# A change to a kernel

A Trainium2 kernel in Tile. Each change is traced through the code before it is run; then its result is given, and at the end why.

## The inputs

From the reference program:

~~~python
D_MODEL = 1024
BATCH = 1
SEQ = 256
DEPTH = 1
D_RNN = 1024
RNN_HEADS = 16
RNN_HEAD_DIM = D_RNN // RNN_HEADS
CONV_WIDTH = 4
LRU_C = 8.0
D_SG = 1024
SG_GROUPS = 8
SG_GROUP_DIM = D_SG // SG_GROUPS
SG_CHUNK = 128
N_EXPERTS = 32
TOP_K = 4
D_EXPERT = 1024
SWIGLU_LIMIT = 7.0
SWIGLU_ALPHA = 1.702
MOE_BLOCK = 256
EPS = 1e-6
N_MOD = 6
IN_SPLITS = (D_RNN, 2 * D_RNN, 2 * D_RNN + D_SG, 2 * D_RNN + 2 * D_SG, 2 * D_RNN + 2 * D_SG + D_MODEL)
D_IN = 2 * D_RNN + 2 * D_SG + 2 * D_MODEL
kernel_name = "hybrid_rglru_gmlp_moe_adaln"
_first_inputs = setup_inputs
_narrow_inputs = setup_inputs
~~~

The reference program's inputs, by name, type and shape:

~~~text
x: float32 [1, 256, 1024]
c: float32 [1, 1024]
ada_w: float32 [1, 1024, 6144]
ada_b: float32 [1, 6144]
norm1_g: float32 [1, 1024]
w_in: float32 [1, 1024, 6144]
conv_w: float32 [1, 4, 1024]
conv_b: float32 [1, 1024]
lru_wa: float32 [1, 16, 64, 64]
lru_ba: float32 [1, 1024]
lru_wx: float32 [1, 16, 64, 64]
lru_bx: float32 [1, 1024]
lru_lam: float32 [1, 1024]
sg_ln_g: float32 [1, 1024]
sg_ln_b: float32 [1, 1024]
sg_ws: float32 [1, 8, 128, 128]
sg_bs: float32 [1, 8, 128]
w_br_rnn: float32 [1, 1024, 1024]
w_br_sg: float32 [1, 1024, 1024]
w_out: float32 [1, 1024, 1024]
norm2_g: float32 [1, 1024]
w_router: float32 [1, 1024, 32]
b_router: float32 [1, 32]
w_gu: float32 [1, 32, 1024, 2048]
b_gu: float32 [1, 32, 2048]
w_down: float32 [1, 32, 1024, 1024]
b_down: float32 [1, 32, 1024]
final_g: float32 [1024]
~~~

## The kernel

This version passes the check below. Parts that the changes do not touch are left out, as marked.

~~~python
from contextlib import ExitStack
import concourse.bass as bass
import concourse.tile as tile
from concourse import mybir
from concourse._compat import with_exitstack
F32 = mybir.dt.float32
F32R = mybir.dt.float32r
I32 = mybir.dt.int32
AF = mybir.ActivationFunctionType
OP = mybir.AluOpType
PSUM = bass.MemoryType.PSUM
D = 1024
S = 256
TB = S // 128
KB = D // 128
E = 32
EPS = 1e-6
NS = 20
NH = 6
BIG = 3.0e38
LIMIT = 7.0
ALPHA = 1.702
ADA_STEPS = {6, 8, 9, 10, 11, 12, 13, 14, 15, 16, 17, 18, 19, 20, 21, 22}
LO_POOL = {0, 1, 2, 3, 6, 9, 12, 20, 23, 26, 28}
C_C, C_AB, C_G1, C_CW, C_CB, C_BA, C_BX, C_LAM = 0, 8, 56, 64, 96, 104, 112, 120
N_COLS = 128
R_LNG, R_LNB, R_BS, R_G2, R_FG = 0, 1, 2, 3, 4
@with_exitstack
def layer(ctx: ExitStack, tc: tile.TileContext, x, cols, rows, ada_w, ada_b, w_in, lru_wa, lru_wx,
          sg_ws, w_br_rnn, w_br_sg, w_out, w_router, b_router, w_gu, b_gu, w_down, b_down, out):
    nc = tc.nc
    sb = ctx.enter_context(tc.tile_pool(name="sb", bufs=1))
    pp = ctx.enter_context(tc.tile_pool(name="pp", bufs=1, space=PSUM))
    ctx.enter_context(tc.manual_schedule())
    slots = ctx.enter_context(tc.tile_pool(name="slots", bufs=NS))
    halves = ctx.enter_context(tc.tile_pool(name="halves", bufs=NH))
    B = [pp.tile([128, 512], F32, name=f"bank{i}") for i in range(8)]
    def t(shape, name, dt=F32):
        return sb.tile(shape, dt, name=name)
    stream, at, where, left, waiting, R = [], [0], {}, [NS], [], {}
    def want(key, src, shape):
        stream.append((key, src, shape))
    def new(name, dt=F32):
        assert left[0] > 0, name
        left[0] -= 1
        return slots.tile([128, 2048], dt, name=name, tag="slot")
    def pump():
        while at[0] < len(stream) and left[0]:
            key, src, (a, b) = stream[at[0]]
            at[0] += 1
            w = where[key] = new("_".join(str(k) for k in key))
            nc.sync.dma_start(view(w, a, a * b), src)
    def give():
        left[0] += 1
        if waiting:
            n, dt = waiting.pop(0)
            R[n] = new(n, dt)
        pump()
    def secure(*names, dt=F32):
        for n in names:
            if left[0]:
                R[n] = new(n, dt)
            else:
                waiting.append((n, dt))
    def view(w, a, n=2048):
        return w[:, :n].rearrange("p (a b) -> p a b", a=a)
    def blocks(w, k0, k1, c0, c1):
        return w[k0 * 128:k1 * 128, c0:c1].rearrange("(k p) c -> p k c", p=128)
    for p in range(4):
        for part in range(2):
# ... lines 71 to 87 left out
    for i, (g, h, src, shp) in enumerate(late):
# ... lines 89 to 96 left out
    for e in range(E):
        for k in range(KB):
            want(("gu", e, k), blocks(w_gu[e], k, k + 1, 0, 2 * D), (1, 2048))
        for k in range(4):
            want(("dn", e, k), blocks(w_down[e], 2 * k, 2 * k + 2, 0, D), (2, 1024))
    xv = view(new("x"), TB)
    nc.sync.dma_start(xv, x.rearrange("(t p) d -> p t d", p=128))
    colt = t([128, N_COLS], "colt")
    nc.scalar.dma_start(colt, cols)
    secure("xh", "wab", "ws", "acc")
    secure("hh", "hl", dt=F32R)
    pump()
    ident = t([128, 128], "ident")
    ones = t([128, 128], "ones")
    lt = t([128, 128], "lt")
    iota = t([128, 128], "iota")
    eps = t([128, 1], "eps")
    nc.vector.memset(ones, 1.0)
    nc.vector.memset(eps, EPS)
    nc.gpsimd.affine_select(ident, ones, pattern=[[-1, 128]], compare_op=OP.is_equal, fill=0.0,
                            base=0, channel_multiplier=1)
    nc.gpsimd.affine_select(lt, ones, pattern=[[1, 128]], compare_op=OP.is_gt, fill=0.0,
                            base=0, channel_multiplier=-1)
    nc.gpsimd.iota(iota, pattern=[[1, 128]], base=0, channel_multiplier=0, allow_small_or_imprecise_dtypes=True)
    tmp = [t([128, 512], f"tmp{i}") for i in range(7)]
    gt2h = t([128, 512], "gt2h")
    wsn = [tmp[4 + h].rearrange("p (g s) -> p g s", g=4) for h in range(2)]
    wsT = R["ws"][:, 1024:].rearrange("p (g t) -> p g t", g=8)
    wab = view(R["wab"], 16)
    nc.gpsimd.memset(R["wab"], 0.0)
    cs = t([128, 8], "cs")
    nc.scalar.activation(cs, colt[:, C_C:C_C + 8], AF.Tanh, scale=0.5)
    nc.vector.scalar_tensor_tensor(cs, cs, 1.0, colt[:, C_C:C_C + 8], op0=OP.add, op1=OP.mult)
    nc.vector.tensor_scalar(cs, cs, 0.5, None, op0=OP.mult)
    st = t([128, 8], "st")
    xh = view(R["xh"], TB)
    for b in range(TB):
        nc.scalar.activation(xh[:, b], xv[:, b], AF.Square, accum_out=st[:, b:b + 1])
    nc.scalar.activation(st[:, 2:4], st[:, 0:2], AF.Sqrt, bias=eps, scale=1.0 / D)
    nc.vector.reciprocal(st[:, 4:6], st[:, 2:4])
    for b in range(TB):
        nc.vector.tensor_scalar(xh[:, b], xv[:, b], st[:, 4 + b:5 + b], None, op0=OP.mult)
    for h in range(2):
        nc.scalar.dma_start(wsn[h], sg_ws[4 * h:4 * h + 4].rearrange("g t s -> t g s"))
    for a, w in enumerate((lru_wa, lru_wx)):
        wr_ = w.rearrange("(c h) i j -> h i c j", h=2)
        for h in range(2):
            nc.scalar.dma_start(wab[h * 64:(h + 1) * 64, a * 8:(a + 1) * 8, h * 64:(h + 1) * 64], wr_[h])
    lam = colt[:, C_LAM:C_LAM + 8]
    sp = t([128, 4, 8], "sp")
    sp2 = t([128, 8], "sp2")
    nc.vector.tensor_scalar(sp[:, 0], lam, -1.0, None, op0=OP.mult)
    nc.vector.tensor_tensor(sp[:, 1], sp[:, 0], lam, op=OP.min)
    nc.scalar.activation(sp[:, 1], sp[:, 1], AF.Exp)
    nc.vector.tensor_scalar(sp[:, 2], sp[:, 1], 2.0, None, op0=OP.add)
    nc.vector.reciprocal(sp[:, 2], sp[:, 2])
    nc.vector.tensor_tensor(sp[:, 1], sp[:, 1], sp[:, 2], op=OP.mult)
    nc.vector.tensor_tensor(sp[:, 2], sp[:, 1], sp[:, 1], op=OP.mult)
    nc.vector.tensor_scalar(sp[:, 3], sp[:, 2], 1.0 / 17, 1.0 / 15, op0=OP.mult, op1=OP.add)
    for k in (13, 11, 9, 7, 5, 3, 1):
        nc.vector.tensor_tensor(sp[:, 3], sp[:, 3], sp[:, 2], op=OP.mult)
        nc.vector.tensor_scalar(sp[:, 3], sp[:, 3], 1.0 / k, None, op0=OP.add)
    nc.vector.tensor_tensor(sp[:, 3], sp[:, 3], sp[:, 1], op=OP.mult)
    nc.vector.tensor_scalar(sp[:, 0], sp[:, 0], 0.0, None, op0=OP.max)
    nc.vector.scalar_tensor_tensor(sp2, sp[:, 3], 2.0, sp[:, 0], op0=OP.mult, op1=OP.add)
    nc.vector.tensor_scalar(sp2, sp2, 2.0, None, op0=OP.mult)
    hb = t([128, 16], "hb")
    nc.vector.tensor_scalar(hb, colt[:, C_BA:C_BA + 16], 0.5, None, op0=OP.mult)
    ab = t([128, 2, 8], "ab")
    nc.vector.tensor_copy(ab[:, 0], colt[:, C_AB:C_AB + 8])
    nc.vector.tensor_scalar(ab[:, 1], colt[:, C_AB + 8:C_AB + 16], 1.0, None, op0=OP.add)
    parts = {}
    def split(u):
        i, h = divmod(u, 2)
        w = where["w", i][:, h * 1024:(h + 1) * 1024]
        hi = halves.tile([128, 1024], F32R, name=f"hi{u}", tag="half")
        lo = halves.tile([128, 1024], F32R, name=f"lo{u}", tag="half")
        parts[u] = hi, lo
        nc.scalar.activation(hi, w, AF.Copy)
        (nc.gpsimd if i in LO_POOL else nc.vector).tensor_tensor(lo, w, hi.bitcast(F32), op=OP.subtract)
        if h:
            give()
    def mm(o, a, b, start, stop):
        nc.tensor.matmul(o, a, b, start=start, stop=stop, skip_group_check=True)
    def half(u):
        nk, n = chunks[u // 2][2]
        wh, wl = (w.rearrange("p (k n) -> p k n", n=n) for w in parts.pop(u))
        return nk // 2, n, wh, wl
    def mm_t(u, banks, k0, first, last, a_hi, a_lo):
        nk, n, wh, wl = half(u)
        for k in range(nk):
            kk = k0 + k
            for nb in range(n // 128):
                o = banks[nb // 2][:, (nb % 2) * 256:(nb % 2) * 256 + 256]
                c = slice(nb * 128, nb * 128 + 128)
                mm(o, wh[:, k, c], a_hi[:, kk], first and k == 0 and nb % 2 == 0, False)
                mm(o, wh[:, k, c], a_lo[:, kk], False, False)
                mm(o, wl[:, k, c], a_hi[:, kk], False, last and k == nk - 1)
# ... lines 195 to 207 left out
    def transposes(p):
        for k in range(2):
            for b in range(TB):
                kb = 2 * p + k
                nc.tensor.transpose(B[4 + p % 2][:, k * 256 + b * 128:k * 256 + b * 128 + 128],
                                    xh[:, b, kb * 128:(kb + 1) * 128], ident)
    g1 = t([128, 2, 8], "g1")
    def ada1(p):
        acc = tmp[p % 2]
        for part in range(2):
            a = acc[:, part * 256:(part + 1) * 256]
            v = view(where["a1", p, part], 8)
            nc.vector.tensor_scalar(a, v[:, 0], cs[:, 0:1], None, op0=OP.mult)
            for kb in range(1, 8):
                nc.vector.scalar_tensor_tensor(a, v[:, kb], cs[:, kb:kb + 1], a, op0=OP.mult, op1=OP.add)
            give()
        for j in range(4):
            mm(B[6][:, 4 * p + j:4 * p + j + 1], acc[:, j * 128:(j + 1) * 128], ones[:, 0:1], True, True)
        ps = B[6][:, 4 * p:4 * p + 4].rearrange("p (a k) -> p a k", a=2)
        k2 = slice(2 * p, 2 * p + 2)
        nc.vector.tensor_tensor(g1[:, :, k2], ps, ab[:, :, k2], op=OP.add)
        nc.vector.tensor_tensor(g1[:, 1, k2], g1[:, 1, k2], colt[:, C_G1 + 2 * p:C_G1 + 2 * p + 2], op=OP.mult)
        for k in range(2):
            kb = 2 * p + k
            hf = tmp[2 + k][:, :256]
            nc.vector.tensor_scalar(hf, B[4 + p % 2][:, k * 256:(k + 1) * 256], g1[:, 1, kb:kb + 1],
                                    g1[:, 0, kb:kb + 1], op0=OP.mult, op1=OP.add)
            nc.scalar.activation(hh[:, kb], hf, AF.Copy)
            nc.vector.tensor_tensor(hl[:, kb], hf, hh[:, kb].bitcast(F32), op=OP.subtract)
# ... lines 237 to 250 left out
    bsb = R["ws"][:, :1024]
    brb = t([128, E], "brb")
    def spatial_weights():
        for h in range(2):
            for g in range(4):
                nc.gpsimd.affine_select(wsn[h][:, g], wsn[h][:, g], pattern=[[-1, 128]], compare_op=OP.is_ge,
                                        fill=0.0, base=0, channel_multiplier=1)
                nc.tensor.transpose(B[6 + h][:, g * 128:g * 128 + 128], wsn[h][:, g], ident)
            nc.scalar.activation(R["ws"][:, 1024 + h * 512:1536 + h * 512], B[6 + h], AF.Copy)
    def spread_row(r, dst):
        for h in range(2):
            stg = tmp[5 + h][0:1, :]
            nc.gpsimd.dma_start(stg, rows[r:r + 1, h * 512:(h + 1) * 512])
            nc.gpsimd.partition_broadcast(dst[:, h * 512:(h + 1) * 512], stg)
    def rows_1():
        spread_row(R_BS, bsb)
        nc.gpsimd.dma_start(tmp[6][0:1, :E], b_router)
        nc.gpsimd.partition_broadcast(brb, tmp[6][0:1, :E])
    def rows_2():
        spread_row(R_LNG, R["ln"][:, :1024])
        spread_row(R_LNB, R["ln"][:, 1024:])
    def rows_3():
        spread_row(R_G2, R["v2"][:, :1024])
    def ada2_init(part):
        acc = R["acc"]
        nc.gpsimd.memset(acc, 0.0)
        nc.gpsimd.dma_start(acc[0:1], ada_b[:, 2048 * (1 + part):2048 * (2 + part)])
    def ada2(n):
        nc.vector.scalar_tensor_tensor(R["acc"], where["a2", n], cs[:, n % 8:n % 8 + 1], R["acc"],
                                       op0=OP.mult, op1=OP.add)
        give()
    def ada2_spread(part):
        acc = R["acc"]
        if not part:
            gt1b, sh2b = R["v1"][:, :1024], R["v1"][:, 1024:]
        g2s = R["v2"][:, :1024]
        for j in range(4):
# ... lines 288 to 294 left out
            elif j < 2:
                nc.vector.scalar_tensor_tensor(g2s[:, c], bk, 1.0, g2s[:, c], op0=OP.add, op1=OP.mult)
            else:
                h = slice((j - 2) * 64, (j - 2) * 64 + 64)
                nc.scalar.activation(gt2h[h], bk[h], AF.Copy)
    def conv(cb):
        z = B[cb // 2][:, (cb % 2) * 256:(cb % 2) * 256 + 256]
        xc = view(R["xc"], 8)[:, cb]
        cw = [colt[:, C_CW + w * 8 + cb:C_CW + w * 8 + cb + 1] for w in range(4)]
        nc.scalar.activation(xc, z, AF.Identity, bias=colt[:, C_CB + cb:C_CB + cb + 1], scale=cw[3])
        for d in (1, 2, 3):
            nc.vector.scalar_tensor_tensor(xc[:, d:], z[:, :S - d], cw[3 - d], xc[:, d:], op0=OP.mult, op1=OP.add)
    def gates(cb):
        bk = B[6 + cb % 2]
        xc = view(R["xc"], 8)[:, cb]
# ... lines 310 to 317 left out
    def gates_ew(q):
        th, ti, d = tmp[2 * (q % 2)], tmp[2 * (q % 2) + 1], tmp[4]
        c = slice(q * 512, (q + 1) * 512)
        a, p, xc = R["a"][:, c], R["p"][:, c], R["xc"][:, c]
        nc.vector.tensor_scalar(d, th, 1.0, None, op0=OP.add)
        nc.vector.reciprocal(d, d)
        nc.vector.scalar_tensor_tensor(d, th, 2.0, d, op0=OP.mult, op1=OP.mult)
        nc.vector.tensor_scalar(a, d, -1.0, 1.0, op0=OP.mult, op1=OP.add)
        nc.vector.scalar_tensor_tensor(p, d, 2.0, d, op0=OP.subtract, op1=OP.mult)
        nc.vector.scalar_tensor_tensor(xc, ti, 1.0, xc, op0=OP.add, op1=OP.mult)
    def rnn_sqrt():
        p = R["p"]
        nc.scalar.activation(p, p, AF.Sqrt, scale=-0.25)
    def rnn_scan(q):
        c = slice(q * 512, (q + 1) * 512)
        p, xc = R["p"][:, c], R["xc"][:, c]
        nc.gpsimd.tensor_tensor(xc, p, xc, op=OP.mult)
        for j in range(2):
            cc = slice(q * 512 + j * 256, q * 512 + j * 256 + 256)
            nc.vector.tensor_tensor_scan(R["p"][:, cc], R["a"][:, cc], R["xc"][:, cc], 0.0,
                                         op0=OP.mult, op1=OP.add)
    def part_of(hi, lo, c, v):
        nc.scalar.activation(hi[:, c], v, AF.Copy)
        nc.vector.tensor_tensor(lo[:, c], v, hi[:, c].bitcast(F32), op=OP.subtract)
    def rnn_y(q):
        c = slice(q * 512, (q + 1) * 512)
        h, g = R["p"][:, c], R["gg"][:, c]
        nc.vector.tensor_tensor(g, h, g, op=OP.mult)
        part_of(R["yh"], R["yl"], c, g)
    def act_t(nm, hf, banks, f, scale=1.0):
        for j in range(2):
            c = slice(hf * 1024 + j * 512, hf * 1024 + j * 512 + 512)
            nc.scalar.activation(R[nm][:, c], banks[j], f, scale=scale)
# ... lines 351 to 353 left out
    def gelu_v(hf, banks):
        v = view(R["v"], TB)
        for b in range(TB):
            c = slice(hf * 512, (hf + 1) * 512)
            nc.scalar.activation(v[:, b, c], banks[b], AF.Gelu_apprx_tanh)
            nc.vector.bn_stats(bst[:, b, hf], v[:, b, c])
    def ln_sqrt():
        for b in range(TB):
            nc.vector.bn_aggr(mv[:, b], bst[:, b])
        nc.scalar.activation(rs, mv[:, :, 1], AF.Sqrt, bias=eps)
# ... lines 364 to 374 left out
        bk = B[6 + q % 2]
# ... lines 376 to 389 left out
    def sg_split(q):
        c = slice(q * 512, (q + 1) * 512)
        part_of(R["sh"], R["sl"], c, R["u"][:, c])
    def merge_r(hf, banks):
        for j in range(2):
            c = slice(hf * 1024 + j * 512, hf * 1024 + j * 512 + 512)
            nc.vector.scalar_tensor_tensor(R["gr"][:, c], R["gr"][:, c], 1.0, banks[j],
                                           op0=OP.add, op1=OP.mult)
    def merge_s(hf, banks):
        for j in range(2):
            c = slice(hf * 1024 + j * 512, hf * 1024 + j * 512 + 512)
            m, s_ = R["gr"][:, c], R["gs"][:, c]
            nc.vector.scalar_tensor_tensor(s_, s_, 1.0, banks[j], op0=OP.add, op1=OP.mult)
            nc.vector.tensor_tensor(m, m, s_, op=OP.add)
            part_of(R["hh"], R["hl"], c, m)
    pairs = [(B[4], B[5]), (B[0], B[1]), (B[2], B[3])]
    bo = {g: pairs[i % 3] for i, g in enumerate(groups + ["bra", "brb", "bsa", "bsb"])}
    obanks = [B[2], B[3], B[4], B[5]]
    after = {}
    def at_step(i, *fs):
        after.setdefault(i, []).extend(fs)
    def L(f, *a, **k):
        return lambda: f(*a, **k)
    def drop(*names):
        for n in names:
            R.pop(n)
            give()
    GE = AF.Gelu_apprx_tanh
    at_step(3, *[L(conv, cb) for cb in range(4)], spatial_weights, L(secure, "a", "p"), L(drop, "xh"),
            L(ada2_init, 0))
    at_step(4, *[L(conv, cb) for cb in range(4, 8)], rows_1)
    at_step(5, L(act_t, "gg", 0, bo["ga"], GE), L(gates, 0), L(gates, 1))
    at_step(6, L(gates, 2), L(gates, 3), L(gates_ew, 0), L(secure, "v"))
    at_step(7, L(act_t, "gg", 1, bo["gb"], GE), L(gates, 4), L(gates, 5), L(gates_ew, 1), L(secure, "ln"))
    at_step(8, L(gates, 6), L(gates, 7), L(gates_ew, 2), L(drop, "wab"))
# ... lines 425 to 436 left out
    at_step(21, L(act_t, "gs", 0, bo["gsa"], AF.Tanh, 0.5), L(sg_split, 3), L(drop, "u"))
    at_step(23, L(act_t, "gs", 1, bo["gsb"], AF.Tanh, 0.5))
    at_step(25, L(merge_r, 0, bo["bra"]))
    at_step(27, L(merge_r, 1, bo["brb"]), L(secure, "h2"), L(drop, "yh", "yl"))
    at_step(29, L(merge_s, 0, bo["bsa"]))
    at_step(31, L(merge_s, 1, bo["bsb"]), L(secure, "h2T"), L(drop, "sh", "sl", "gr", "gs"))
    ada_end = sorted(ada_at)
    at_step(ada_end[7], L(ada2_spread, 0), L(ada2_init, 1))
    at_step(ada_end[15], L(ada2_spread, 1), L(drop, "acc"))
    def product(u):
        i, j = divmod(u, 2)
# ... lines 448 to 471 left out
        for f in after.get(i, ()):
            f()
    gt1b, sh2b, g2s = R["v1"][:, :1024], R["v1"][:, 1024:], R["v2"][:, :1024]
    wr = tmp[6][:, :KB * E].rearrange("p (k e) -> p k e", k=KB)
    nc.scalar.dma_start(wr, w_router.rearrange("(k p) e -> p k e", p=128))
    h2 = view(R["h2"], TB)
    h2T = view(R["h2T"], 8)
    tbk = [B[0], B[1], B[6], B[7]]
    for b in range(TB):
# ... lines 481 to 499 left out
    for r in range(2):
        for j in range(4):
            mm(B[2][32 * j:32 * j + 32, :S], wr[:, 4 * r + j], h2T[:, 4 * r + j], r == 0, r == 1)
    part = tmp[4][:, :S]
    fold = tmp[5][:, :E]
    nc.vector.tensor_tensor(fold, ident[:, 0:32], ident[:, 32:64], op=OP.add)
    nc.vector.tensor_tensor(fold, fold, ident[:, 64:96], op=OP.add)
    nc.vector.tensor_tensor(fold, fold, ident[:, 96:128], op=OP.add)
    nc.vector.tensor_copy(part, B[2][:, :S])
    for b in range(TB):
        mm(B[3][:, b * E:(b + 1) * E], part[:, b * 128:(b + 1) * 128], fold, True, True)
# ... lines 511 to 537 left out
    selr = selt.rearrange("p (b n) -> p b n", b=TB)
    def select(q):
        for b in range(TB):
            nc.vector.tensor_tensor(sel[:, b], iota[:, None, :].to_broadcast([128, 2, 128]),
                                    posm[:, b, 2 * q:2 * q + 2, None].to_broadcast([128, 2, 128]), op=OP.is_equal)
    h2h, h2l = view(R["hh"], TB), view(R["hl"], TB)
    XT = [[halves.tile([128, 4, 256], F32, name=f"xt{q}{h}", tag="half") for h in range(2)] for q in range(2)]
    def gather(q, j, bk):
        for d in range(2):
            c = slice((2 * j + d) * 128, (2 * j + d) * 128 + 128)
            n = 0
            for b in range(TB):
                for hp in (h2h, h2l):
                    mm(bk[:, d * 256:(d + 1) * 256], hp[:, b, c], selr[:, b], n == 0, n == 3)
                    n += 1
        nc.scalar.activation(XT[q % 2][j // 2][:, 2 * (j % 2):2 * (j % 2) + 2], bk.rearrange("p (d n) -> p d n", d=2), AF.Copy)
# ... lines 554 to 561 left out
    for b in range(TB):
        nc.vector.tensor_scalar(wt[:, b], wt[:, b], sm[:, 2, b:b + 1], None, op0=OP.mult)
    for j in range(4):
        gather(0, j, [B[6], B[7], B[0], B[1]][j])
    secure("bgu")
    drop("h2")
    bgu = R["bgu"]
    bdn = halves.tile([128, 1024], F32, name="bdn", tag="half")
    fgb = halves.tile([128, 1024], F32, name="fgb", tag="half")
    spread_row(R_FG, fgb)
    nc.gpsimd.memset(bgu, 0.0)
    nc.gpsimd.memset(bdn, 0.0)
    nc.scalar.dma_start(bgu[0:E], b_gu)
    nc.scalar.dma_start(bdn[0:E], b_down)
    G, U, G2, U2, O, T = B[0:6]
    C = B[6:8]
    gcl, sig, act, aT = tmp[0], tmp[1], tmp[2], tmp[3]
    osb = [tmp[4], tmp[5]]
    selw = tmp[6][:, :256].rearrange("p (b n) -> p b n", b=TB)
    selT = tmp[6][:, 256:]
    def pick(e, n):
        return ident[:, e:e + 1].to_broadcast([128, n])
    def bias(dst, row, e):
        for h in range(2):
            mm(dst[h * 64:(h + 1) * 64], pick(e, 64), row[:, h * 512:(h + 1) * 512], True, False)
    def xt(e, k, s0):
        return XT[(e // 2) % 2][k // 4][:, k % 4, (e % 2) * 128 + s0:(e % 2) * 128 + s0 + 64]
    def up_products(e, k, g, u, s0):
        w = where["gu", e, k]
        for i, dst in enumerate((g, u)):
            for h in range(2):
                mm(dst[h * 64:(h + 1) * 64], xt(e, k, s0), w[:, i * 1024 + h * 512:i * 1024 + (h + 1) * 512],
                   False, k == KB - 1)
    def down_products(e, k, o):
        w = view(where["dn", e, k], 2)
        for kk in range(2):
            kb = 2 * k + kk
            a = aT.rearrange("p (i h s) -> p i h s", i=4, h=2)[:, kb % 4, kb // 4]
            for h in range(2):
                mm(o[h * 64:(h + 1) * 64], a, w[:, kk, h * 512:(h + 1) * 512], False, kb == KB - 1)
    def swiglu(g, u):
        nc.vector.tensor_scalar(gcl, g, LIMIT, None, op0=OP.min)
        nc.scalar.activation(sig, gcl, AF.Sigmoid, scale=ALPHA)
        nc.vector.tensor_scalar(act, u, LIMIT, -LIMIT, op0=OP.min, op1=OP.max)
        nc.vector.tensor_tensor(sig, sig, gcl, op=OP.mult)
        nc.vector.scalar_tensor_tensor(act, act, 1.0, sig, op0=OP.add, op1=OP.mult)
    def act_T(bk):
        for i in range(4):
            nc.tensor.transpose(bk[:, i * 128:(i + 1) * 128], act[:, i * 128:(i + 1) * 128], ident)
        nc.scalar.activation(aT, bk, AF.Copy)
    def weights_T(e, s0, bk):
        for b in range(TB):
            nc.vector.tensor_scalar(selw[:, b].rearrange("p (h s) -> p h s", h=2),
                                    iota[:, None, s0:s0 + 64].to_broadcast([128, 2, 64]),
                                    posm[:, b, e:e + 1], wt[:, b, e:e + 1], op0=OP.is_equal, op1=OP.mult)
        for b in range(TB):
            nc.tensor.transpose(bk[:, b * 128:(b + 1) * 128], selw[:, b], ident)
        nc.scalar.activation(selT, bk[:, :256], AF.Copy)
    def scale_out(o, dst):
        nc.vector.tensor_tensor(dst, o, gt2h, op=OP.mult)
    def combine(src):
        for b in range(TB):
            for h in range(2):
                r = slice(h * 64, (h + 1) * 64)
                mm(C[h], selT[r, b * 128:(b + 1) * 128], src[r], True, True)
            for h in range(2):
                c = slice(h * 512, (h + 1) * 512)
                nc.vector.tensor_tensor(xv[:, b, c], C[h], xv[:, b, c], op=OP.add)
    selx = t([128, TB, 128], "selx", F32R)
    pr = t([128, TB], "pr")
    def rare(e):
        XR = [tmp[3].rearrange("p (k s) -> p k s", k=4), tmp[4].rearrange("p (k s) -> p k s", k=4)]
        nc.vector.tensor_scalar(pr, posm[:, :, e], -128.0, None, op0=OP.add)
        for b in range(TB):
            nc.vector.tensor_scalar(selx[:, b], iota, pr[:, b:b + 1], None, op0=OP.is_equal)
        for d in range(8):
            bk = B[4 + d // 4]
            n = 0
            for b in range(TB):
                for hp in (h2h, h2l):
                    mm(bk[:, (d % 4) * 128:(d % 4) * 128 + 128], hp[:, b, d * 128:(d + 1) * 128], selx[:, b],
                       n == 0, n == 3)
                    n += 1
        for h in range(2):
            nc.scalar.activation(XR[h], B[4 + h].rearrange("p (k s) -> p k s", k=4), AF.Copy)
        wt2 = [tmp[5], tmp[6]]
        n = 0
        for k in range(KB):
            for i in range(4):
                c = slice(i * 512, (i + 1) * 512)
                nc.sync.dma_start(wt2[n % 2], w_gu[e, k * 128:(k + 1) * 128, c])
                if k == 0:
                    mm(B[i], pick(e, 128), bgu[:, c], True, False)
                mm(B[i], XR[k // 4][:, k % 4], wt2[n % 2], False, k == KB - 1)
                n += 1
        aX = [tmp[3], tmp[4]]
        for h in range(2):
            swiglu(B[h], B[2 + h])
            for i in range(4):
                nc.tensor.transpose(T[:, i * 128:(i + 1) * 128], act[:, i * 128:(i + 1) * 128], ident)
            nc.scalar.activation(aX[h], T, AF.Copy)
        for kb in range(KB):
            for h in range(2):
                c = slice(h * 512, (h + 1) * 512)
                nc.sync.dma_start(wt2[n % 2], w_down[e, kb * 128:(kb + 1) * 128, c])
                if kb == 0:
                    mm(B[h], pick(e, 128), bdn[:, c], True, False)
                mm(B[h], aX[kb // 4][:, (kb % 4) * 128:(kb % 4) * 128 + 128], wt2[n % 2], False, kb == KB - 1)
                n += 1
        for b in range(TB):
            nc.vector.tensor_scalar(selw[:, b], iota, pr[:, b:b + 1], wt[:, b, e:e + 1], op0=OP.is_equal, op1=OP.mult)
            nc.tensor.transpose(T[:, b * 128:(b + 1) * 128], selw[:, b], ident)
        nc.scalar.activation(selT, T[:, :256], AF.Copy)
        for h in range(2):
            for r in range(2):
                nc.scalar.dma_start(tmp[3][r * 64:(r + 1) * 64], gt2h[h * 64:(h + 1) * 64])
            nc.vector.tensor_tensor(act, B[h], tmp[3], op=OP.mult)
            for b in range(TB):
                c = slice(h * 512, (h + 1) * 512)
                mm(C[b], selT[:, b * 128:(b + 1) * 128], act, True, True)
                nc.vector.tensor_tensor(xv[:, b, c], C[b], xv[:, b, c], op=OP.add)
    for e in range(E):
        n_e = nc.values_load(cnt[0:1, e:e + 1], min_val=0, max_val=S)
        bias(G, bgu[:, :1024], e)
        bias(U, bgu[:, 1024:], e)
        for half in range(2):
            ks = range(4 * half, 4 * half + 4)
            for k in ks:
                up_products(e, k, G, U, 0)
            with tc.If(n_e > 64):
                if not half:
                    bias(G2, bgu[:, :1024], e)
                    bias(U2, bgu[:, 1024:], e)
                for k in ks:
                    up_products(e, k, G2, U2, 64)
            for k in ks:
                give()
        if e % 2 == 0 and e + 2 < E:
            select(e // 2 + 1)
        weights_T(e, 0, C[1])
        if e + 2 - e % 2 < E:
            for j in range(2):
                gather(e // 2 + 1, 2 * (e % 2) + j, [C[0], T][j])
        swiglu(G, U)
        act_T(T)
        bias(O, bdn, e)
        for k in range(4):
            down_products(e, k, O)
        scale_out(O, osb[e % 2])
        combine(osb[e % 2])
        with tc.If(n_e > 64):
            swiglu(G2, U2)
            act_T(T)
            weights_T(e, 64, C[1])
            bias(O, bdn, e)
            for k in range(4):
                down_products(e, k, O)
            scale_out(O, osb[e % 2])
            combine(osb[e % 2])
            with tc.If(n_e > 128):
                rare(e)
        for k in range(4):
            give()
    for b in range(TB):
        for h in range(2):
            nc.scalar.activation(tmp[2 * b + h], xv[:, b, h * 512:(h + 1) * 512], AF.Square,
                                 accum_out=sm[:, h, b:b + 1])
        nc.vector.tensor_tensor(st[:, b:b + 1], sm[:, 0, b:b + 1], sm[:, 1, b:b + 1], op=OP.add)
        nc.scalar.activation(st[:, 2 + b:3 + b], st[:, b:b + 1], AF.Sqrt, bias=eps, scale=1.0 / D)
        nc.vector.reciprocal(st[:, 4 + b:5 + b], st[:, 2 + b:3 + b])
        for h in range(2):
            c = slice(h * 512, (h + 1) * 512)
# ... lines 734 to 739 left out
    def col(a):
        return a.reshape(-1, 128).T
    cols = np.concatenate([col(v[n].reshape(-1)) for n in
                           ("c", "ada_b", "norm1_g", "conv_w", "conv_b", "lru_ba", "lru_bx", "lru_lam")], axis=1)
# ... lines 744 to 751 left out
def kernel(**inputs):
# ... lines 753 to 757 left out
    for name, a in _layout(inputs).items():
        a = np.ascontiguousarray(a)
        arrays[f"in_{name}"] = a
        args.append(nc.dram_tensor(f"in_{name}", a.shape, mybir.dt.from_np(a.dtype), kind="ExternalInput").ap())
    args.append(nc.dram_tensor("out", (S, D), F32, kind="ExternalOutput").ap())
# ... lines 763 to 767 left out
~~~

## The check

Each version is built for the chip and then run in the instruction-level simulator with its race detector on. The run must end, and the outputs must be finite and agree with the reference within bounds. A version can fail by a data race, a semaphore race, a deadlock, NaN or inf, wrong values, a read of memory that it has not written, or a refusal by the build. The simulator fills memory that was never written with NaN and refuses most reads of bytes that still belong to an earlier tile. Tile gives a tile its slot at its first write; tiles of one tag take their slots in the order in which the code first writes them, while other ready work may be reordered; a deadlock over slots is found when the kernel is built.

## Change 1, to the kernel above

~~~diff
--- before.py
+++ after.py
@@ -30,6 +30,7 @@
           sg_ws, w_br_rnn, w_br_sg, w_out, w_router, b_router, w_gu, b_gu, w_down, b_down, out):
     nc = tc.nc
     sb = ctx.enter_context(tc.tile_pool(name="sb", bufs=1))
+    tmps = ctx.enter_context(tc.tile_pool(name="tmps", bufs=6))
     pp = ctx.enter_context(tc.tile_pool(name="pp", bufs=1, space=PSUM))
     ctx.enter_context(tc.manual_schedule())
     slots = ctx.enter_context(tc.tile_pool(name="slots", bufs=NS))
@@ -37,7 +38,7 @@
     B = [pp.tile([128, 512], F32, name=f"bank{i}") for i in range(8)]
     def t(shape, name, dt=F32):
         return sb.tile(shape, dt, name=name)
-    stream, at, where, left, waiting, R = [], [0], {}, [NS], [], {}
+    stream, at, where, left, waiting, R, hooks = [], [0], {}, [NS], [], {}, {}
     def want(key, src, shape):
         stream.append((key, src, shape))
     def new(name, dt=F32):
@@ -50,6 +51,8 @@
             at[0] += 1
             w = where[key] = new("_".join(str(k) for k in key))
             nc.sync.dma_start(view(w, a, a * b), src)
+            if key in hooks:
+                hooks[key]()
     def give():
         left[0] += 1
         if waiting:
@@ -102,9 +105,22 @@
     xv = view(new("x"), TB)
     nc.sync.dma_start(xv, x.rearrange("(t p) d -> p t d", p=128))
     colt = t([128, N_COLS], "colt")
-    nc.scalar.dma_start(colt, cols)
+    nc.sync.dma_start(colt, cols)
+    tmp = [tmps.tile([128, 512], F32, name=f"tmp{i}", tag="tmp") for i in range(6)]
+    gt2h = t([128, 512], "gt2h")
     secure("xh", "wab", "ws", "acc")
     secure("hh", "hl", dt=F32R)
+    wsn = [tmp[4 + h].rearrange("p (g s) -> p g s", g=4) for h in range(2)]
+    wab = view(R["wab"], 16)
+    nc.gpsimd.memset(R["wab"], 0.0)
+    def small_loads():
+        for h in range(2):
+            nc.sync.dma_start(wsn[h], sg_ws[4 * h:4 * h + 4].rearrange("g t s -> t g s"))
+        for a, w in enumerate((lru_wa, lru_wx)):
+            wr_ = w.rearrange("(c h) i j -> h i c j", h=2)
+            for h in range(2):
+                nc.sync.dma_start(wab[h * 64:(h + 1) * 64, a * 8:(a + 1) * 8, h * 64:(h + 1) * 64], wr_[h])
+    hooks[("w", 1)] = small_loads
     pump()
     ident = t([128, 128], "ident")
     ones = t([128, 128], "ones")
@@ -118,50 +134,22 @@
     nc.gpsimd.affine_select(lt, ones, pattern=[[1, 128]], compare_op=OP.is_gt, fill=0.0,
                             base=0, channel_multiplier=-1)
     nc.gpsimd.iota(iota, pattern=[[1, 128]], base=0, channel_multiplier=0, allow_small_or_imprecise_dtypes=True)
-    tmp = [t([128, 512], f"tmp{i}") for i in range(7)]
-    gt2h = t([128, 512], "gt2h")
-    wsn = [tmp[4 + h].rearrange("p (g s) -> p g s", g=4) for h in range(2)]
     wsT = R["ws"][:, 1024:].rearrange("p (g t) -> p g t", g=8)
-    wab = view(R["wab"], 16)
-    nc.gpsimd.memset(R["wab"], 0.0)
+    st = t([128, 8], "st")
+    xh = view(R["xh"], TB)
+    for b in range(TB):
+        nc.scalar.activation(xh[:, b], xv[:, b], AF.Square, accum_out=st[:, b:b + 1])
+    nc.scalar.activation(st[:, 2:4], st[:, 0:2], AF.Sqrt, bias=eps, scale=1.0 / D)
+    nc.vector.reciprocal(st[:, 4:6], st[:, 2:4])
+    for b in range(TB):
+        nc.vector.tensor_scalar(xh[:, b], xv[:, b], st[:, 4 + b:5 + b], None, op0=OP.mult)
     cs = t([128, 8], "cs")
     nc.scalar.activation(cs, colt[:, C_C:C_C + 8], AF.Tanh, scale=0.5)
     nc.vector.scalar_tensor_tensor(cs, cs, 1.0, colt[:, C_C:C_C + 8], op0=OP.add, op1=OP.mult)
     nc.vector.tensor_scalar(cs, cs, 0.5, None, op0=OP.mult)
-    st = t([128, 8], "st")
-    xh = view(R["xh"], TB)
-    for b in range(TB):
-        nc.scalar.activation(xh[:, b], xv[:, b], AF.Square, accum_out=st[:, b:b + 1])
-    nc.scalar.activation(st[:, 2:4], st[:, 0:2], AF.Sqrt, bias=eps, scale=1.0 / D)
-    nc.vector.reciprocal(st[:, 4:6], st[:, 2:4])
-    for b in range(TB):
-        nc.vector.tensor_scalar(xh[:, b], xv[:, b], st[:, 4 + b:5 + b], None, op0=OP.mult)
-    for h in range(2):
-        nc.scalar.dma_start(wsn[h], sg_ws[4 * h:4 * h + 4].rearrange("g t s -> t g s"))
-    for a, w in enumerate((lru_wa, lru_wx)):
-        wr_ = w.rearrange("(c h) i j -> h i c j", h=2)
-        for h in range(2):
-            nc.scalar.dma_start(wab[h * 64:(h + 1) * 64, a * 8:(a + 1) * 8, h * 64:(h + 1) * 64], wr_[h])
-    lam = colt[:, C_LAM:C_LAM + 8]
-    sp = t([128, 4, 8], "sp")
-    sp2 = t([128, 8], "sp2")
-    nc.vector.tensor_scalar(sp[:, 0], lam, -1.0, None, op0=OP.mult)
-    nc.vector.tensor_tensor(sp[:, 1], sp[:, 0], lam, op=OP.min)
-    nc.scalar.activation(sp[:, 1], sp[:, 1], AF.Exp)
-    nc.vector.tensor_scalar(sp[:, 2], sp[:, 1], 2.0, None, op0=OP.add)
-    nc.vector.reciprocal(sp[:, 2], sp[:, 2])
-    nc.vector.tensor_tensor(sp[:, 1], sp[:, 1], sp[:, 2], op=OP.mult)
-    nc.vector.tensor_tensor(sp[:, 2], sp[:, 1], sp[:, 1], op=OP.mult)
-    nc.vector.tensor_scalar(sp[:, 3], sp[:, 2], 1.0 / 17, 1.0 / 15, op0=OP.mult, op1=OP.add)
-    for k in (13, 11, 9, 7, 5, 3, 1):
-        nc.vector.tensor_tensor(sp[:, 3], sp[:, 3], sp[:, 2], op=OP.mult)
-        nc.vector.tensor_scalar(sp[:, 3], sp[:, 3], 1.0 / k, None, op0=OP.add)
-    nc.vector.tensor_tensor(sp[:, 3], sp[:, 3], sp[:, 1], op=OP.mult)
-    nc.vector.tensor_scalar(sp[:, 0], sp[:, 0], 0.0, None, op0=OP.max)
-    nc.vector.scalar_tensor_tensor(sp2, sp[:, 3], 2.0, sp[:, 0], op0=OP.mult, op1=OP.add)
-    nc.vector.tensor_scalar(sp2, sp2, 2.0, None, op0=OP.mult)
-    hb = t([128, 16], "hb")
-    nc.vector.tensor_scalar(hb, colt[:, C_BA:C_BA + 16], 0.5, None, op0=OP.mult)
+    cz = R["acc"][:, :256].rearrange("p (k m) -> p k m", k=8)
+    nc.gpsimd.memset(R["acc"][:, :256], 0.0)
+    nc.vector.tensor_copy(cz[:, :, 0], cs)
     ab = t([128, 2, 8], "ab")
     nc.vector.tensor_copy(ab[:, 0], colt[:, C_AB:C_AB + 8])
     nc.vector.tensor_scalar(ab[:, 1], colt[:, C_AB + 8:C_AB + 16], 1.0, None, op0=OP.add)
@@ -215,12 +203,12 @@
     def ada1(p):
         acc = tmp[p % 2]
         for part in range(2):
-            a = acc[:, part * 256:(part + 1) * 256]
             v = view(where["a1", p, part], 8)
-            nc.vector.tensor_scalar(a, v[:, 0], cs[:, 0:1], None, op0=OP.mult)
-            for kb in range(1, 8):
-                nc.vector.scalar_tensor_tensor(a, v[:, kb], cs[:, kb:kb + 1], a, op0=OP.mult, op1=OP.add)
+            for kb in range(8):
+                j = 32 * (kb % 4)
+                mm(B[7][j:j + 32, part * 256:(part + 1) * 256], cz[:, kb], v[:, kb], kb < 4, kb >= 4)
             give()
+        nc.scalar.activation(acc, B[7], AF.Copy)
         for j in range(4):
             mm(B[6][:, 4 * p + j:4 * p + j + 1], acc[:, j * 128:(j + 1) * 128], ones[:, 0:1], True, True)
         ps = B[6][:, 4 * p:4 * p + 4].rearrange("p (a k) -> p a k", a=2)
@@ -259,13 +247,13 @@
             nc.scalar.activation(R["ws"][:, 1024 + h * 512:1536 + h * 512], B[6 + h], AF.Copy)
     def spread_row(r, dst):
         for h in range(2):
-            stg = tmp[5 + h][0:1, :]
+            stg = tmp[4 + h][0:1, :]
             nc.gpsimd.dma_start(stg, rows[r:r + 1, h * 512:(h + 1) * 512])
             nc.gpsimd.partition_broadcast(dst[:, h * 512:(h + 1) * 512], stg)
     def rows_1():
         spread_row(R_BS, bsb)
-        nc.gpsimd.dma_start(tmp[6][0:1, :E], b_router)
-        nc.gpsimd.partition_broadcast(brb, tmp[6][0:1, :E])
+        nc.gpsimd.dma_start(tmp[5][0:1, :E], b_router)
+        nc.gpsimd.partition_broadcast(brb, tmp[5][0:1, :E])
     def rows_2():
         spread_row(R_LNG, R["ln"][:, :1024])
         spread_row(R_LNB, R["ln"][:, 1024:])
@@ -297,6 +285,27 @@
             else:
                 h = slice((j - 2) * 64, (j - 2) * 64 + 64)
                 nc.scalar.activation(gt2h[h], bk[h], AF.Copy)
+    sp = t([128, 4, 8], "sp")
+    sp2 = t([128, 8], "sp2")
+    hb = t([128, 16], "hb")
+    def decay():
+        lam = colt[:, C_LAM:C_LAM + 8]
+        nc.vector.tensor_scalar(sp[:, 0], lam, -1.0, None, op0=OP.mult)
+        nc.vector.tensor_tensor(sp[:, 1], sp[:, 0], lam, op=OP.min)
+        nc.scalar.activation(sp[:, 1], sp[:, 1], AF.Exp)
+        nc.vector.tensor_scalar(sp[:, 2], sp[:, 1], 2.0, None, op0=OP.add)
+        nc.vector.reciprocal(sp[:, 2], sp[:, 2])
+        nc.vector.tensor_tensor(sp[:, 1], sp[:, 1], sp[:, 2], op=OP.mult)
+        nc.vector.tensor_tensor(sp[:, 2], sp[:, 1], sp[:, 1], op=OP.mult)
+        nc.vector.tensor_scalar(sp[:, 3], sp[:, 2], 1.0 / 17, 1.0 / 15, op0=OP.mult, op1=OP.add)
+        for k in (13, 11, 9, 7, 5, 3, 1):
+            nc.vector.tensor_tensor(sp[:, 3], sp[:, 3], sp[:, 2], op=OP.mult)
+            nc.vector.tensor_scalar(sp[:, 3], sp[:, 3], 1.0 / k, None, op0=OP.add)
+        nc.vector.tensor_tensor(sp[:, 3], sp[:, 3], sp[:, 1], op=OP.mult)
+        nc.vector.tensor_scalar(sp[:, 0], sp[:, 0], 0.0, None, op0=OP.max)
+        nc.vector.scalar_tensor_tensor(sp2, sp[:, 3], 2.0, sp[:, 0], op0=OP.mult, op1=OP.add)
+        nc.vector.tensor_scalar(sp2, sp2, 2.0, None, op0=OP.mult)
+        nc.vector.tensor_scalar(hb, colt[:, C_BA:C_BA + 16], 0.5, None, op0=OP.mult)
     def conv(cb):
         z = B[cb // 2][:, (cb % 2) * 256:(cb % 2) * 256 + 256]
         xc = view(R["xc"], 8)[:, cb]
@@ -415,7 +424,7 @@
             R.pop(n)
             give()
     GE = AF.Gelu_apprx_tanh
-    at_step(3, *[L(conv, cb) for cb in range(4)], spatial_weights, L(secure, "a", "p"), L(drop, "xh"),
+    at_step(3, *[L(conv, cb) for cb in range(4)], spatial_weights, decay, L(secure, "a", "p"), L(drop, "xh"),
             L(ada2_init, 0))
     at_step(4, *[L(conv, cb) for cb in range(4, 8)], rows_1)
     at_step(5, L(act_t, "gg", 0, bo["ga"], GE), L(gates, 0), L(gates, 1))
@@ -439,7 +448,8 @@
     at_step(25, L(merge_r, 0, bo["bra"]))
     at_step(27, L(merge_r, 1, bo["brb"]), L(secure, "h2"), L(drop, "yh", "yl"))
     at_step(29, L(merge_s, 0, bo["bsa"]))
-    at_step(31, L(merge_s, 1, bo["bsb"]), L(secure, "h2T"), L(drop, "sh", "sl", "gr", "gs"))
+    at_step(31, L(merge_s, 1, bo["bsb"]), L(secure, "h2T", "bgu"), L(secure, "brs", dt=F32R),
+            L(drop, "sh", "sl", "gr", "gs"))
     ada_end = sorted(ada_at)
     at_step(ada_end[7], L(ada2_spread, 0), L(ada2_init, 1))
     at_step(ada_end[15], L(ada2_spread, 1), L(drop, "acc"))
@@ -472,7 +482,7 @@
         for f in after.get(i, ()):
             f()
     gt1b, sh2b, g2s = R["v1"][:, :1024], R["v1"][:, 1024:], R["v2"][:, :1024]
-    wr = tmp[6][:, :KB * E].rearrange("p (k e) -> p k e", k=KB)
+    wr = tmp[5][:, :KB * E].rearrange("p (k e) -> p k e", k=KB)
     nc.scalar.dma_start(wr, w_router.rearrange("(k p) e -> p k e", p=128))
     h2 = view(R["h2"], TB)
     h2T = view(R["h2T"], 8)
@@ -501,7 +511,7 @@
         for j in range(4):
             mm(B[2][32 * j:32 * j + 32, :S], wr[:, 4 * r + j], h2T[:, 4 * r + j], r == 0, r == 1)
     part = tmp[4][:, :S]
-    fold = tmp[5][:, :E]
+    fold = tmp[5][:, KB * E:(KB + 1) * E]
     nc.vector.tensor_tensor(fold, ident[:, 0:32], ident[:, 32:64], op=OP.add)
     nc.vector.tensor_tensor(fold, fold, ident[:, 64:96], op=OP.add)
     nc.vector.tensor_tensor(fold, fold, ident[:, 96:128], op=OP.add)
@@ -563,27 +573,36 @@
         nc.vector.tensor_scalar(wt[:, b], wt[:, b], sm[:, 2, b:b + 1], None, op0=OP.mult)
     for j in range(4):
         gather(0, j, [B[6], B[7], B[0], B[1]][j])
-    secure("bgu")
     drop("h2")
-    bgu = R["bgu"]
-    bdn = halves.tile([128, 1024], F32, name="bdn", tag="half")
+    bex = R["bgu"][:, :1536]
+    brs, two = R["brs"][:, :1536], R["brs"][:, 1536:1600]
     fgb = halves.tile([128, 1024], F32, name="fgb", tag="half")
     spread_row(R_FG, fgb)
-    nc.gpsimd.memset(bgu, 0.0)
-    nc.gpsimd.memset(bdn, 0.0)
-    nc.scalar.dma_start(bgu[0:E], b_gu)
-    nc.scalar.dma_start(bdn[0:E], b_down)
+    for r in range(2):
+        for h in range(2):
+            dst = bex[r * 64 + h * 32:r * 64 + (h + 1) * 32]
+            nc.scalar.dma_start(dst[:, :1024].rearrange("e (a j) -> e a j", a=2),
+                                b_gu.rearrange("e (a h j) -> e h a j", a=2, h=2)[:, h])
+            nc.scalar.dma_start(dst[:, 1024:], b_down[:, h * 512:(h + 1) * 512])
+    nc.scalar.activation(brs, bex, AF.Copy)
+    nc.vector.tensor_tensor(brs[64:128], bex[64:128], brs[64:128].bitcast(F32), op=OP.subtract)
+    nc.vector.tensor_tensor(two, ident[:, :64], ident[:, 64:], op=OP.add)
+    drop("bgu")
     G, U, G2, U2, O, T = B[0:6]
     C = B[6:8]
-    gcl, sig, act, aT = tmp[0], tmp[1], tmp[2], tmp[3]
-    osb = [tmp[4], tmp[5]]
-    selw = tmp[6][:, :256].rearrange("p (b n) -> p b n", b=TB)
-    selT = tmp[6][:, 256:]
-    def pick(e, n):
-        return ident[:, e:e + 1].to_broadcast([128, n])
-    def bias(dst, row, e):
-        for h in range(2):
-            mm(dst[h * 64:(h + 1) * 64], pick(e, 64), row[:, h * 512:(h + 1) * 512], True, False)
+    gcl, sig, act, aT = (tmps.tile([128, 512], F32, name=n, tag="tmp") for n in ("gcl", "sig", "act", "aT"))
+    osb = gcl
+    osx = [tmps.tile([128, 512], F32R, name=n, tag="tmp") for n in ("osxh", "osxl")]
+    osw = halves.tile([128, 1024], F32R, name="osw", tag="half")
+    osn = [osw[:, :512], osw[:, 512:]]
+    selw = act[:, :256].rearrange("p (b n) -> p b n", b=TB)
+    selT = [t([128, 256], f"selT{i}", F32R) for i in range(2)]
+    selX = t([128, 256], "selX", F32R)
+    wsl = t([128, 3], "wsl")
+    own = [R["brs"][:, 1600 + i * 128:1728 + i * 128] for i in range(2)]
+    pr = t([128, TB], "pr")
+    def bias(dst, i, e):
+        mm(dst, own[e % 2], brs[:, i * 512:(i + 1) * 512], True, False)
     def xt(e, k, s0):
         return XT[(e // 2) % 2][k // 4][:, k % 4, (e % 2) * 128 + s0:(e % 2) * 128 + s0 + 64]
     def up_products(e, k, g, u, s0):
@@ -605,32 +624,38 @@
         nc.vector.tensor_scalar(act, u, LIMIT, -LIMIT, op0=OP.min, op1=OP.max)
         nc.vector.tensor_tensor(sig, sig, gcl, op=OP.mult)
         nc.vector.scalar_tensor_tensor(act, act, 1.0, sig, op0=OP.add, op1=OP.mult)
-    def act_T(bk):
-        for i in range(4):
-            nc.tensor.transpose(bk[:, i * 128:(i + 1) * 128], act[:, i * 128:(i + 1) * 128], ident)
-        nc.scalar.activation(aT, bk, AF.Copy)
-    def weights_T(e, s0, bk):
+    def act_T(bk, dst):
+        for h in range(2):
+            for i in (2 * h, 2 * h + 1):
+                nc.tensor.transpose(bk[:, i * 128:(i + 1) * 128], act[:, i * 128:(i + 1) * 128], ident)
+            c = slice(h * 256, (h + 1) * 256)
+            nc.scalar.activation(dst[:, c], bk[:, c], AF.Copy)
+    def weigh(e, s0):
         for b in range(TB):
             nc.vector.tensor_scalar(selw[:, b].rearrange("p (h s) -> p h s", h=2),
                                     iota[:, None, s0:s0 + 64].to_broadcast([128, 2, 64]),
                                     posm[:, b, e:e + 1], wt[:, b, e:e + 1], op0=OP.is_equal, op1=OP.mult)
+    def weigh_T(dst, w):
         for b in range(TB):
-            nc.tensor.transpose(bk[:, b * 128:(b + 1) * 128], selw[:, b], ident)
-        nc.scalar.activation(selT, bk[:, :256], AF.Copy)
-    def scale_out(o, dst):
-        nc.vector.tensor_tensor(dst, o, gt2h, op=OP.mult)
-    def combine(src):
-        for b in range(TB):
-            for h in range(2):
-                r = slice(h * 64, (h + 1) * 64)
-                mm(C[h], selT[r, b * 128:(b + 1) * 128], src[r], True, True)
-            for h in range(2):
-                c = slice(h * 512, (h + 1) * 512)
-                nc.vector.tensor_tensor(xv[:, b, c], C[h], xv[:, b, c], op=OP.add)
-    selx = t([128, TB, 128], "selx", F32R)
-    pr = t([128, TB], "pr")
+            nc.tensor.transpose(T[:, b * 128:(b + 1) * 128], selw[:, b], ident)
+        nc.vector.tensor_reduce(w, T[:, :256], axis=mybir.AxisListType.X, op=OP.add)
+        nc.vector.tensor_scalar(dst, T[:, :256], 0.0, None, op0=OP.not_equal)
+    def scale_out(o, w, g, dst):
+        nc.vector.scalar_tensor_tensor(osb, o, w, g, op0=OP.mult, op1=OP.mult)
+        nc.scalar.activation(dst[0], osb, AF.Copy)
+        nc.vector.tensor_tensor(dst[1], osb, dst[0].bitcast(F32), op=OP.subtract)
+    def combine(b, src, sT):
+        for h in range(2):
+            r = slice(h * 64, (h + 1) * 64)
+            for q in range(2):
+                mm(C[h], sT[r, b * 128:(b + 1) * 128], src[q][r], q == 0, q == 1)
+    def add_out(b):
+        for h in range(2):
+            c = slice(h * 512, (h + 1) * 512)
+            nc.vector.tensor_tensor(xv[:, b, c], C[h], xv[:, b, c], op=OP.add)
     def rare(e):
-        XR = [tmp[3].rearrange("p (k s) -> p k s", k=4), tmp[4].rearrange("p (k s) -> p k s", k=4)]
+        XR = [aT.rearrange("p (k s) -> p k s", k=4), act.rearrange("p (k s) -> p k s", k=4)]
+        selx = selX.rearrange("p (b s) -> p b s", b=TB)
         nc.vector.tensor_scalar(pr, posm[:, :, e], -128.0, None, op0=OP.add)
         for b in range(TB):
             nc.vector.tensor_scalar(selx[:, b], iota, pr[:, b:b + 1], None, op0=OP.is_equal)
@@ -644,87 +669,100 @@
                     n += 1
         for h in range(2):
             nc.scalar.activation(XR[h], B[4 + h].rearrange("p (k s) -> p k s", k=4), AF.Copy)
-        wt2 = [tmp[5], tmp[6]]
+        wt2 = [gcl, sig]
         n = 0
+        for i in range(4):
+            mm(B[i], two[:, (i % 2) * 32 + e:(i % 2) * 32 + e + 1].to_broadcast([128, 128]),
+               brs[:, (i // 2) * 512:(i // 2) * 512 + 512], True, False)
         for k in range(KB):
             for i in range(4):
-                c = slice(i * 512, (i + 1) * 512)
-                nc.sync.dma_start(wt2[n % 2], w_gu[e, k * 128:(k + 1) * 128, c])
-                if k == 0:
-                    mm(B[i], pick(e, 128), bgu[:, c], True, False)
+                nc.sync.dma_start(wt2[n % 2], w_gu[e, k * 128:(k + 1) * 128, i * 512:(i + 1) * 512])
                 mm(B[i], XR[k // 4][:, k % 4], wt2[n % 2], False, k == KB - 1)
                 n += 1
-        aX = [tmp[3], tmp[4]]
+        aX, wt2 = [aT, gcl], [sig, act]
         for h in range(2):
             swiglu(B[h], B[2 + h])
-            for i in range(4):
-                nc.tensor.transpose(T[:, i * 128:(i + 1) * 128], act[:, i * 128:(i + 1) * 128], ident)
-            nc.scalar.activation(aX[h], T, AF.Copy)
+            act_T(T, aX[h])
+        for h in range(2):
+            mm(B[h], two[:, h * 32 + e:h * 32 + e + 1].to_broadcast([128, 128]), brs[:, 1024:1536], True, False)
         for kb in range(KB):
             for h in range(2):
-                c = slice(h * 512, (h + 1) * 512)
-                nc.sync.dma_start(wt2[n % 2], w_down[e, kb * 128:(kb + 1) * 128, c])
-                if kb == 0:
-                    mm(B[h], pick(e, 128), bdn[:, c], True, False)
+                nc.sync.dma_start(wt2[n % 2], w_down[e, kb * 128:(kb + 1) * 128, h * 512:(h + 1) * 512])
                 mm(B[h], aX[kb // 4][:, (kb % 4) * 128:(kb % 4) * 128 + 128], wt2[n % 2], False, kb == KB - 1)
                 n += 1
         for b in range(TB):
             nc.vector.tensor_scalar(selw[:, b], iota, pr[:, b:b + 1], wt[:, b, e:e + 1], op0=OP.is_equal, op1=OP.mult)
-            nc.tensor.transpose(T[:, b * 128:(b + 1) * 128], selw[:, b], ident)
-        nc.scalar.activation(selT, T[:, :256], AF.Copy)
+        weigh_T(selX, wsl[:, 2:3])
         for h in range(2):
             for r in range(2):
-                nc.scalar.dma_start(tmp[3][r * 64:(r + 1) * 64], gt2h[h * 64:(h + 1) * 64])
-            nc.vector.tensor_tensor(act, B[h], tmp[3], op=OP.mult)
+                nc.scalar.dma_start(aT[r * 64:(r + 1) * 64], gt2h[h * 64:(h + 1) * 64])
+            scale_out(B[h], wsl[:, 2:3], aT, osx)
             for b in range(TB):
                 c = slice(h * 512, (h + 1) * 512)
-                mm(C[b], selT[:, b * 128:(b + 1) * 128], act, True, True)
+                for q in range(2):
+                    mm(C[b], selX[:, b * 128:(b + 1) * 128], osx[q], q == 0, q == 1)
                 nc.vector.tensor_tensor(xv[:, b, c], C[b], xv[:, b, c], op=OP.add)
     for e in range(E):
         n_e = nc.values_load(cnt[0:1, e:e + 1], min_val=0, max_val=S)
-        bias(G, bgu[:, :1024], e)
-        bias(U, bgu[:, 1024:], e)
+        if e % 2 == 0 and e + 2 < E:
+            select(e // 2 + 1)
+        weigh(e, 0)
+        nc.vector.tensor_copy(own[e % 2].rearrange("p (h s) -> p h s", h=2),
+                              two.bitcast(F32)[:, e::32, None].to_broadcast([128, 2, 64]))
+        bias(G, 0, e)
+        bias(U, 1, e)
         for half in range(2):
             ks = range(4 * half, 4 * half + 4)
             for k in ks:
                 up_products(e, k, G, U, 0)
+            if not half:
+                weigh_T(selT[e % 2], wsl[:, e % 2:e % 2 + 1])
             with tc.If(n_e > 64):
                 if not half:
-                    bias(G2, bgu[:, :1024], e)
-                    bias(U2, bgu[:, 1024:], e)
+                    bias(G2, 0, e)
+                    bias(U2, 1, e)
                 for k in ks:
                     up_products(e, k, G2, U2, 64)
             for k in ks:
                 give()
-        if e % 2 == 0 and e + 2 < E:
-            select(e // 2 + 1)
-        weights_T(e, 0, C[1])
+        swiglu(G, U)
         if e + 2 - e % 2 < E:
             for j in range(2):
-                gather(e // 2 + 1, 2 * (e % 2) + j, [C[0], T][j])
-        swiglu(G, U)
-        act_T(T)
-        bias(O, bdn, e)
+                gather(e // 2 + 1, 2 * (e % 2) + j, [T, O][j])
+        if e:
+            combine(0, osn, selT[1 - e % 2])
+            add_out(0)
+        act_T(G, aT)
+        bias(O, 2, e)
         for k in range(4):
             down_products(e, k, O)
-        scale_out(O, osb[e % 2])
-        combine(osb[e % 2])
+        if e:
+            combine(1, osn, selT[1 - e % 2])
+        scale_out(O, wsl[:, e % 2:e % 2 + 1], gt2h, osn)
+        if e:
+            add_out(1)
         with tc.If(n_e > 64):
+            weigh(e, 64)
+            weigh_T(selX, wsl[:, 2:3])
             swiglu(G2, U2)
-            act_T(T)
-            weights_T(e, 64, C[1])
-            bias(O, bdn, e)
+            act_T(G2, aT)
+            bias(O, 2, e)
             for k in range(4):
                 down_products(e, k, O)
-            scale_out(O, osb[e % 2])
-            combine(osb[e % 2])
+            scale_out(O, wsl[:, 2:3], gt2h, osx)
+            for b in range(TB):
+                combine(b, osx, selX)
+                add_out(b)
             with tc.If(n_e > 128):
                 rare(e)
         for k in range(4):
             give()
     for b in range(TB):
-        for h in range(2):
-            nc.scalar.activation(tmp[2 * b + h], xv[:, b, h * 512:(h + 1) * 512], AF.Square,
+        combine(b, osn, selT[(E - 1) % 2])
+        add_out(b)
+    for b in range(TB):
+        for h in range(2):
+            nc.scalar.activation([gcl, sig, act, aT][2 * b + h], xv[:, b, h * 512:(h + 1) * 512], AF.Square,
                                  accum_out=sm[:, h, b:b + 1])
         nc.vector.tensor_tensor(st[:, b:b + 1], sm[:, 0, b:b + 1], sm[:, 1, b:b + 1], op=OP.add)
         nc.scalar.activation(st[:, 2 + b:3 + b], st[:, b:b + 1], AF.Sqrt, bias=eps, scale=1.0 / D)
~~~

### Trace

1. The hunks in order.
   - Pool `tmps` (bufs=6, tag "tmp") is added.
   - `hooks` is called from `pump`.
   - `colt` moves to the sync queue. `tmp` shrinks from 7 to 6 tiles. `small_loads` fills `wsn` and `wab` when `("w", 1)` is pumped.
   - `cz` is laid in `R["acc"][:, :256]`.
   - `ada1` moves to TensorE in B[7].
   - Staging moves to tmp[4] and tmp[5].
   - `decay` moves to step 3.
   - `bgu` and `brs` are secured at step 31.
   - `wr` and `fold` share tmp[5].
   - Biases become F32R hi/lo rows, with `two` and `own`.
   - New tiles: `gcl`, `sig`, `act`, `aT`, `osxh`, `osxl`, `osw`, `selT` x2, `selX`, `wsl`.
   - The expert loop delays `combine` by one expert, and `rare` gets new buffers.

2. Does the hook run before its data is read? `spatial_weights` reads `wsn` at step 3 and `gates(0)` reads `wab` at step 5. `split` reads `where["w", i]`, so chunk 1 is pumped by then. The `memset` of `R["wab"]` is traced before the first `pump()`, so the block loads land on zeros. Between load and use the printed code touches tmp[0..3] only: `ada1` takes `tmp[p % 2]` and `tmp[2 + k]`. Closed as far as printed.

3. `cz`: `memset` of 256 columns, then `cz[:, :, 0]` = `cs`, shape [128, 8]. `cz[:, kb]` is a [128, 32] stationary. Its product fills 32 rows, of which only row 0 is nonzero. For part 0:
   - kb=0..3 write quadrants 0, 32, 64, 96 with start;
   - kb=4..7 accumulate onto the same quadrants.

   Part 1 then starts in columns 256..511 of the same bank. Does its start spoil part 0? The Trainium skill's PSUM page says a first_mm clears bits over bank x quadrant, not data. Part 0 has no later accumulation, so its sums stay. Four starts cover all 128 partitions, so `nc.scalar.activation(acc, B[7], AF.Copy)` reads only written words. The ones-matmul adds the four rows, which gives the full K sum.

4. Is `R["acc"]` overwritten while `cz` is needed? `ada2_init(0)` runs in `after[3]`. Its `memset` follows `ada1(3)` provided that call comes before step 3's hooks. The call site is in a left-out part, but `hh[:, 6]` and `hh[:, 7]` are written by `ada1(3)` and are the last K blocks for `conv` at step 3. B[7] is next written by `spatial_weights`, also in step 3.

5. Staging: `rows_1` writes tmp[4] and tmp[5] after `spatial_weights` has read them. `b_router` then reuses tmp[5] row 0 after its broadcast, and tracked dependencies order that. `wr` takes tmp[5] columns 0..255 and `fold` takes 256..287, so they are disjoint. Use of tmp[5] in lines 481 to 499 is not visible.

6. Slot counts at step 31: `h2T`, `bgu`, `brs` may all wait. `drop("sh", "sl", "gr", "gs")` gives four times, so all three are served and one slot goes to the stream. After that `drop("bgu")` returns one and `brs` stays, where `bgu` used to stay. The expert phase has the same number of held slots. Counted tiles never exceed 20, and an unwritten tile holds no slot, so no cycle appears.

7. `tmps` reuse: six old tiles and six new ones. The last printed use of an old one is `spread_row(R_FG, fgb)`. The first new write is `act` through `selw` in `weigh(0, 0)`. `osxh` and `osxl` are first written inside the If and are read only inside Ifs after a write. The `half` tag holds four XT tiles, `fgb` and `osw`: six of NH=6, with `bdn` gone.

8. Space per partition: `tmps` 12288 B against 14336 B (-2048), `selT` +2048, `selX` 1024 for `selx` 1024, `wsl` one small padded tile. Growth is a few tens of bytes. The full total cannot be formed because tiles are left out. Slots, halves, tmps and the printed tiles come to roughly 204 KiB before the unseen ones, so the margin is thin, but the passing kernel sat within about 32 B of the same total.

9. Bias rows: `dst` at r*64 + h*32 holds 32 experts, columns (a j) for half h, then the 512 down columns. `brs` is the rounded copy, and rows 64..127 become `bex - brs`, both inputs starting at partition 64. `two[p, c]` is 1 where p % 64 = c. For e=0, `e::32` gives columns 0 and 32; for e=31, 31 and 63. `own` column h*64+s picks rows 32h+e and 64+32h+e, hence hi + lo for half h. `own` ends at 1856, inside 2048. The product fills 128 partitions with start, then `up_products` accumulates on each 64-row half. Both operands are F32R. Only columns of `brs` that were written are read.

10. `weigh_T`: selw[:, b] repeats 64 slots in both halves, so row h*64+s of T carries slot s. A slot matches at most one token, so the reduce over 256 columns is its weight, and `not_equal` yields 1 or 0. An empty slot gives weight 0 and row 0. `scale_out` has one PSUM input with a pointer scalar and an SBUF tensor. `combine` then adds hi and lo.

11. Does the delay mix experts?
    - e=0: selT[0] and osn are written and no combine runs.
    - e=1: selT[1] is written, `combine(0, osn, selT[0])` and `combine(1, ...)` read osn, and only then does `scale_out` overwrite osn.
    - e=2: selT[0] is rewritten after its e=1 reads.
    - e=31 combines 30 with selT[0], and the tail combines with selT[(E - 1) % 2] = selT[1].

    C[0] always receives row tile 0 and C[1] row tile 64 there, with `add_out` between uses.

12. `act` as `selw`: `weigh(e, 0)` writes it at the top, `weigh_T` reads it after half 0, and `swiglu(G, U)` overwrites it later. The If between touches only G2 and U2. `act_T(G, aT)` writes G after `swiglu` has read it. Its transposes of half 1 against ScalarE's read of half 0 share a bank, and Tile serializes same-bank pairs of engines. `gather` uses T and O: T's weights were consumed by VectorE, and O is restarted by `bias(O, 2, e)` after the copy out. The earlier `select` comes after gather(e//2, ...) of expert e-1.

13. `rare`: XR = aT and act, wt2 = gcl and sig. Then aX = [aT, gcl]. For h=1 `swiglu` rewrites gcl before `act_T(T, gcl)`, and aT survives. Bias index i: i//2 picks gate or up and i%2 the half, matching w_gu columns i*512. B[0] and B[1] restart only after both `swiglu` calls. gcl serves as `osb` after all down products. The stationary broadcast of `two` is a zero-step F32R operand; the Trainium skill does not forbid it.

14. No fault stands. The riskiest new access is the delayed read of `osn`, closed by `combine(1, osn, selT[1 - e % 2])` standing before `scale_out`. What remains is the unseen use of tmp, the unseen space total, and builder acceptance of the F32R broadcast and of `e::32`. The forecast is a pass.

Verdict before the run: it passes the check (chance of passing: 82 in 100).

### Result

The version passed the check.

## Why change 1 passed

A near version deadlocked:

~~~text
DeadlockException: Deadlock detected!
Tile sig_2736 (needed by I-2857, InstActivation from kernel.py::623) is waiting for a slot of tag 'tmp' of pool 'tmps' (bufs=6); all of that tag's slots are held by act_2737, gcl_2735, tmp0_84, tmp1_85, tmp2_86, tmp3_87.
If the tiles on a line above must be live at the same time, raise bufs= for their tag or give some of them another tag.
  line 801, in kernel: with tile.TileContext(nc) as tc:
~~~

From that version to this one:

~~~diff
--- before.py
+++ after.py
@@ -763,5 +763,5 @@
     for b in range(TB):
         for h in range(2):
-            nc.scalar.activation(tmp[2 * b + h], xv[:, b, h * 512:(h + 1) * 512], AF.Square,
+            nc.scalar.activation([gcl, sig, act, aT][2 * b + h], xv[:, b, h * 512:(h + 1) * 512], AF.Square,
                                  accum_out=sm[:, h, b:b + 1])
         nc.vector.tensor_tensor(st[:, b:b + 1], sm[:, 0, b:b + 1], sm[:, 1, b:b + 1], op=OP.add)
~~~

The easiest place to break was the handover inside `tmps`. It has `bufs=6`, and six old tiles `tmp0` to `tmp5` share tag "tmp" with six new ones: `gcl`, `sig`, `act`, `aT`, `osxh`, `osxl`. A new tile gets its slot at its first write, so an old one must be finished by then. The final Square pass writes `[gcl, sig, act, aT][2 * b + h]`, so the last printed use of an old tile is `spread_row(R_FG, fgb)`, before the experts.

The near version wrote `tmp[2 * b + h]` there. With b and h each 0 or 1 that is `tmp[0]` to `tmp[3]`, four old tiles still in use after the expert loop. The message lists exactly `tmp0_84` to `tmp3_87` as holders. The other two slots went to `act_2737`, first written through `selw` in `weigh(e, 0)`, and `gcl_2735`, first written in `swiglu`. The next new tile, `sig_2736`, is needed by an InstActivation, likely the Sigmoid of the first `swiglu(G, U)`. It waits for tiles whose last use reads `xv`, which the experts must first finish. The slot rule comes from the stated check and the message; the cycle was found at build, so nothing reached a chip.

The trace in hindsight. Step 7 decided it: it counted six old against six new tiles and placed the last old use before `weigh(0, 0)`. It did not quote the tail line that makes this true, and step 14 ranked the delayed read of `osn` as riskiest instead, where the near version broke on slots. Steps 2, 4, 5 and 8 rested partly on left-out lines, and step 13 on the builder's acceptance of the broadcast of `two`. The result settles the space total, the unseen uses of `tmp` as far as build and simulator go, and the builder's acceptance of that broadcast; behaviour on the chip is not run.

To carry over. When scratch tiles are re-created under a shared tag with exactly as many slots as old tiles, search the code after the long loop for any remaining use of an old handle. One late use keeps its slot held through the loop that must supply its data.
